# A change to a kernel

A Trainium2 kernel in Tile for eight cores. Each change is traced through the code before it is run; then its result is given, and at the end why.

## The inputs

From the reference program:

~~~python
D_MODEL = 1024
BATCH = 1
SEQ = 1024
DEPTH = 1
D_MIX = D_MODEL
M_HEADS = 4
M_DH = 96
M_W = M_HEADS * M_DH
M_CHUNK = 64
M_CONV = 4
A_HEADS = 6
A_KV = 2
A_DH = 64
A_W = A_HEADS * A_DH
A_KVW = A_KV * A_DH
WINDOW = 128
S_HEADS = 4
S_DH = 64
S_W = S_HEADS * S_DH
S_BLOCK = 128
EPS = 1e-6
SPLITS = (M_W, M_W, M_HEADS, M_HEADS, M_W,
          A_W, A_KVW, A_KVW, A_W,
          S_W, S_W, S_W, S_W)
N_IN = int(sum(SPLITS))
OFFSETS = tuple(int(o) for o in np.cumsum(SPLITS)[:-1])
kernel_name = "hymba_style_mlstm_swa_stickbreak"
_drawn_inputs = setup_float32
def setup_float32(seed: int = 0) -> dict:
    key = jax.random.key(0)
    ks = jax.random.split(key, 20)
    nrm = jax.random.normal
    f32 = jnp.float32
    d = D_MODEL
    return {
        "x": nrm(ks[0], (BATCH, SEQ, d), f32),
        "c": nrm(ks[1], (BATCH, d), f32),
        "w_mod": nrm(ks[2], (DEPTH, d, 3 * d), f32) * (0.5 * d ** -0.5),
        "b_mod": nrm(ks[3], (DEPTH, 3 * d), f32) * 0.02,
        "g_pre": 1.0 + 0.05 * nrm(ks[4], (DEPTH, d), f32),
        "g_post": 1.0 + 0.05 * nrm(ks[5], (DEPTH, d), f32),
        "w_in": nrm(ks[6], (DEPTH, d, N_IN), f32) * d ** -0.5,
        "m_conv_w": nrm(ks[7], (DEPTH, M_CONV, M_W), f32) * M_CONV ** -0.5,
        "m_conv_b": nrm(ks[8], (DEPTH, M_W), f32) * 0.02,
        "m_wq": nrm(ks[9], (DEPTH, M_HEADS, M_DH, M_DH), f32) * M_DH ** -0.5,
        "m_wk": nrm(ks[10], (DEPTH, M_HEADS, M_DH, M_DH), f32) * M_DH ** -0.5,
        "m_b_i": nrm(ks[11], (DEPTH, M_HEADS), f32) * 0.1,
        "m_b_f": 3.0 + 0.5 * nrm(ks[12], (DEPTH, M_HEADS), f32),
        "m_norm_g": 1.0 + 0.05 * nrm(ks[13], (DEPTH, M_W), f32),
        "m_skip": 1.0 + 0.05 * nrm(ks[14], (DEPTH, M_W), f32),
        "a_sinks": nrm(ks[15], (DEPTH, A_HEADS), f32) * 0.5,
        "w_out": nrm(ks[16], (DEPTH, D_MIX, d), f32) * D_MIX ** -0.5,
    }
def setup_float32(seed=0):
    import zlib
    import numpy as np
    out = dict(_drawn_inputs(seed))
    spreads = {}
    factors = {'g_post': 3.543,
     'm_conv_b': 7.75,
     'm_b_i': 200.0,
     'm_norm_g': 5.603,
     'm_skip': 8.0,
     'a_sinks': 140.601}
    for name, (base, spread) in spreads.items():
        noise = np.random.default_rng([zlib.crc32(name.encode()), seed]).standard_normal(out[name].shape)
        drawn = base * np.exp(spread * noise) if base else spread * noise
        out[name] = __import__('jax').numpy.asarray(drawn.astype(out[name].dtype))
    for name, factor in factors.items():
        out[name] = (out[name] * factor).astype(out[name].dtype)
    return out
def setup_inputs():
    return {k: jnp.asarray(v).astype(jnp.bfloat16) for k, v in setup_float32(0).items()}
~~~

## The kernel

This version passes the check below.

~~~python
import numpy as np
import ml_dtypes
import concourse.bass as bass
from concourse import mybir
from concourse.libnrt import PhysicalAddress, logical_to_physical_core_id
from concourse.kernels.custom_comms.operand import get_peer_info
BF = mybir.dt.bfloat16
F32 = mybir.dt.float32
ALU = mybir.AluOpType
ACTF = mybir.ActivationFunctionType
AX = mybir.AxisListType
CORES = ("core_a", "core_b", "hbm")
GROUPS = [list(range(8))]
EPS = 1e-6
SLOPES = [2.0 ** (-8.0 * (n + 1) / 6.0) for n in range(6)]
O_MU, O_MV, O_MI, O_MZ = 0, 384, 768, 776
O_AQ, O_AK, O_AV, O_AZ = 1160, 1544, 1672, 1800
O_SQ, O_SK, O_SV, O_SZ = 2184, 2440, 2696, 2952
def input_shard_spec():
    return {
        "w_mod": (None, None, CORES),
        "b_mod": (None, CORES),
    }
def _peer(arm, r):
    logical = arm.logical - arm.logical % 8 + r
    d = PhysicalAddress.from_phys(logical_to_physical_core_id(logical, arm.node_id_4), node_id=arm.node_id_4)
    mask = get_peer_info(arm.pa, d).peer_dma_mask
    return d, mask, bin(mask).count("1")
def _tables():
    p = np.arange(128)
    tok = 2 * (p % 64) + p // 64
    ident = np.eye(128, dtype=np.float32)
    perm = np.zeros((128, 128), np.float32)
    perm[p, tok] = 1.0
    trin = -(tok[:, None] >= tok[None, :]).astype(np.float32)
    negones = -np.ones((128, 128), np.float32)
    bfc = np.concatenate([ident, trin, negones], axis=1).astype(ml_dtypes.bfloat16)
    smask = np.zeros((2, 128, 4, 128), np.float32)
    mmask = np.zeros((2, 128, 2, 128), np.float32)
    for h in range(2):
        t = 2 * p + h
        for b in range(2):
            s = 128 * b + tok
            smask[h, :, 1 - b] = np.where(s[:, None] < t[None, :], 0.0, -30000.0)
            mmask[h, :, b] = np.where(s[:, None] <= t[None, :], 0.0, -1e30)
        smask[h, :, 2] = smask[h, :, 0]
    f8 = np.ones((8, 144), np.float32)
    f8[:, 0:8] = np.eye(8)
    f8[:, 8:16] = np.triu(np.ones((8, 8)), 1)
    s2 = np.concatenate([tok, tok + 128])
    rel = (128 + tok[:, None] - s2[None, :]).astype(np.float32)
    ok = (rel >= 0) & (rel < 128)
    relt = np.zeros((2, 128, 256), np.float32)
    relt[0] = np.where(ok & (s2[None, :] >= 128), rel, 1e30)
    relt[1] = np.where(ok, rel, 1e30)
    flg = np.zeros((2, 128, 1), np.float32)
    flg[1] = 1.0
    return dict(
        bfc=bfc, perm=perm, f8=f8,
        smask=smask.reshape(2, 128, 512).astype(ml_dtypes.bfloat16),
        mmask=mmask.reshape(2, 128, 256).astype(ml_dtypes.bfloat16),
        relt=relt.astype(ml_dtypes.bfloat16), flg=flg,
    )
def kernel(tc, ins, outs):
    nc = tc.nc
    V, A, P, T, SP = nc.vector, nc.scalar, nc.gpsimd, nc.tensor, nc.sync
    out = outs[0]
    tabs = {k: nc.inline_tensor(v, name="tab_" + k) for k, v in _tables().items()}
    pid = nc.partition_id()
    h = nc.snap(pid % 2, min_val=0, max_val=1)
    prv = nc.snap((pid + 7) % 8, min_val=0, max_val=7)
    nz = nc.snap((pid + 7) // 8, min_val=0, max_val=1)
    with tc.sbuf_pool(name="sb", bufs=1) as sb, tc.psum_pool(name="ps", bufs=1) as pp:
        def tile(shape, dt, name, bufs=1, tag=None):
            return sb.tile(shape, dt, name=name, tag=tag or name, bufs=bufs)
        cnt = [0]
        def pst(shape, dt=F32, tag="mm", bufs=None):
            cnt[0] += 1
            return pp.tile(shape, dt, name=f"{tag}{cnt[0]}", tag=tag, bufs=bufs or {"mm": 3, "x": 2, "acc": 1}[tag])
        def after(b, a):
            b, a = getattr(b, "ins", b), getattr(a, "ins", a)
            tc.add_manual_dep(b, a.name, mybir.DependencyInfo(mybir.DependencyClass.NoSync, mybir.DependencyReason.DATA), reason="order")
            return b
        ms = tc.manual_schedule()
        ms.__enter__()
        zer = tile([128, 128], BF, "zer")
        zer5 = tile([128, 512], BF, "zer5")
        V.memset(zer5[:], 0.0)
        V.memset(zer[:], 0.0)
        xb2 = tile([128, 2, 1024], BF, "xb2")
        rowsA = tile([11, 128], BF, "rowsA")
        rowsG = tile([8, 128], BF, "rowsG")
        r8 = lambda ap: ap.rearrange("o (j p) -> (o j) p", p=128)
        ccol = tile([128, 8], BF, "ccol")
        wm = tile([128, 8, 384], BF, "wm")
        wmv = ins["w_mod"][0].rearrange("(p k) c -> p k c", k=8)
        bfc = tile([128, 384], BF, "bfc")
        ident, trin, negones = bfc[:, 0:128], bfc[:, 128:256], bfc[:, 256:384]
        A.dma_start(out=ccol[:], in_=ins["c"].rearrange("o (p k) -> (o p) k", k=8))
        A.dma_start(out=wm[:, 0:4], in_=wmv[:, 0:4])
        A.dma_start(out=wm[:, 4:8], in_=wmv[:, 4:8])
        A.preload_act_table_set("silu_and_others")
        P.dma_start(out=rowsA[8:11], in_=r8(ins["b_mod"]))
        P.dma_start(out=rowsA[0:8], in_=r8(ins["g_pre"]))
        rowsB = tile([28, 96], BF, "rowsB")
        P.dma_start(out=rowsB[0:16], in_=ins["m_conv_w"][0].rearrange("k (g c) -> (k g) c", c=96))
        P.dma_start(out=rowsB[16:20], in_=ins["m_conv_b"].rearrange("o (g c) -> (o g) c", c=96))
        P.dma_start(out=rowsB[20:24], in_=ins["m_norm_g"].rearrange("o (g c) -> (o g) c", c=96))
        P.dma_start(out=rowsB[24:28], in_=ins["m_skip"].rearrange("o (g c) -> (o g) c", c=96))
        P.dma_start(out=rowsG[:], in_=r8(ins["g_post"]))
        wi = ins["w_in"][0].rearrange("(k p) c -> p k c", p=128)
        bulk = []
        def bulk_dma(o, i):
            size = 2 if o.dtype == BF else 4
            for n_ in o.shape:
                size *= n_
            d = SP.dma_start(out=o, in_=i)
            ahead = 0
            for d0, s0 in reversed(bulk):
                if ahead >= 680000:
                    tc.add_manual_dep(d.ins, d0.ins.name, mybir.DependencyInfo(mybir.DependencyClass.Sync, mybir.DependencyReason.DATA), reason="bulk depth")
                    break
                ahead += s0
            bulk.append((d, size))
        def xload(b, who):
            xv = ins["x"][0, bass.ds(who * 128, 128)].rearrange("(t h) d -> h t d", h=2)
            for hh in range(2):
                bulk_dma(xb2[64 * hh:64 * hh + 64, b], xv[hh])
        xload(1, pid)
        bulk_dma(bfc[:], tabs["bfc"][:, :])
        xload(0, prv)
        def wload(name, c0, n, parts=2, tag=None):
            w = tile([128, 8, n], BF, name, tag=tag)
            st = 8 // parts
            for a in range(parts):
                bulk_dma(w[:, st * a:st * a + st], wi[:, st * a:st * a + st, c0:c0 + n])
            return w
        bif = tile([128, 2, 4], BF, "bif")
        P.dma_start(out=bif[:, 0], in_=ins["m_b_i"][0:1, :].partition_broadcast(128).rearrange("p o f -> p (o f)"))
        P.dma_start(out=bif[:, 1], in_=ins["m_b_f"][0:1, :].partition_broadcast(128).rearrange("p o f -> p (o f)"))
        wG = wload("wG", O_MI, 8, 1)
        wS = wload("wS", O_SQ, 512, 8)
        flg = tile([128, 1], F32, "flg")
        bulk_dma(flg[:], tabs["flg"][bass.ds(nz, 1)].rearrange("o p c -> (o p) c"))
        f8 = tile([8, 144], F32, "f8")
        bulk_dma(f8[:], tabs["f8"][:, :])
        ident8, stril8, ones8 = f8[:, 0:8], f8[:, 8:16], f8[:, 16:144]
        erow = f8[:, 16:144]
        perm = tile([128, 128], F32, "perm")
        bulk_dma(perm[:], tabs["perm"][:, :])
        wMu = wload("wMu", O_MU, 384, 4)
        smask = tile([128, 4, 128], BF, "smask")
        bulk_dma(smask[:], tabs["smask"][bass.ds(h, 1)].rearrange("o p (b t) -> (o p) b t", b=4))
        wSv = wload("wSv", O_SV, 256, 2)
        wqk = tile([96, 2, 4, 96], BF, "wqk")
        bulk_dma(wqk[:, 0], ins["m_wq"][0].rearrange("g d e -> d g e"))
        bulk_dma(wqk[:, 1], ins["m_wk"][0].rearrange("g d e -> d g e"))
        wMv = wload("wMn", O_MV, 384, 4)
        mmask = tile([128, 2, 128], BF, "mmask")
        bulk_dma(mmask[:], tabs["mmask"][bass.ds(h, 1)].rearrange("o p (b t) -> (o p) b t", b=2))
        wA = wload("wA", O_AQ, 640, 4)
        relt = tile([128, 256], BF, "relt")
        bulk_dma(relt[:], tabs["relt"][bass.ds(nz, 1)].rearrange("o p c -> (o p) c"))
        snk = tile([128, 6], BF, "snk")
        bulk_dma(snk[:], ins["a_sinks"][0:1, :].partition_broadcast(128).rearrange("p o f -> p (o f)"))
        wZm = wload("wZm", O_MZ, 384, 4)
        wZs = wload("wZs", O_SZ, 256, 2)
        wZa = wload("wZa", O_AZ, 384, 4, "wMn")
        wo = ins["w_out"][0]
        wo_as = tile([128, 5, 1024], BF, "wo_as")
        wo_m = tile([96, 4, 1024], BF, "wo_m")
        wov = wo[384:1024].rearrange("(b p) d -> p b d", p=128)
        wov2 = wo[0:384].rearrange("(g p) d -> p g d", p=96)
        for gg in range(0, 4, 2):
            bulk_dma(wo_m[:, gg:gg + 2], wov2[:, gg:gg + 2])
        for b in range(0, 5, 2):
            bulk_dma(wo_as[:, b:min(b + 2, 5)], wov[:, b:min(b + 2, 5)])
        epsc = tile([128, 1], F32, "epsc")
        V.memset(epsc[:], EPS)
        onesr = tile([128, 128], F32, "onesr")
        V.memset(onesr[:], 1.0)
        onesb = tile([128, 128], BF, "onesb")
        V.memset(onesb[:], 1.0)
        vMs = tile([128, 8, 97], BF, "vMs")
        V.memset(vMs[:, :, 96:97], 1.0)
        moda = tile([128, 8, 3], F32, "moda")
        gMs, gMr = [tile([128, 8, 2], F32, n) for n in ("gMs", "gMr")]
        qkMs, qkMr = [tile([96, 8, 192], BF, n) for n in ("qkMs", "qkMr")]
        vMr = tile([128, 8, 97], BF, "vMr")
        qkSs, qkSr = [tile([64, 8, 192], BF, n) for n in ("qkSs", "qkSr")]
        vSs, vSr = [tile([128, 8, 64], BF, n) for n in ("vSs", "vSr")]
        ymS, ymr = [tile([96, 8, 64], BF, n) for n in ("ymS", "ymr")]
        ysS, ysr = [tile([128, 8, 64], BF, n) for n in ("ysS", "ysr")]
        shared = [moda, gMr, qkMr, vMr, qkSr, vSr, ymr, ysr]
        cc_ctx = tc.collective(replica_groups=GROUPS, shared_outs=[s_[:] for s_ in shared], sems=8)
        cc = cc_ctx.__enter__()
        def coll(k, out_ap, in_ap, **pat):
            inc = cc.remote_dma_broadcast_einops(out_ap, in_ap, remote_sem=cc.sems[k], **pat)
            trig = cc.last_trigger
            cc.wait_inc(cc.sems[k], inc, acquire=[out_ap])
            return trig
        A2A = dict(rearrange="R p S f -> S p R f")
        def keep_warm(n):
            warm = pst([128, 512], tag="acc")
            for _ in range(n):
                T.matmul(warm[:], zer[:], zer5[:], start=True, stop=True, skip_group_check=True)
        keep_warm(8)
        A.activation(ccol[:], ccol[:], ACTF.Silu)
        A.preload_act_table_set("natural_log_exp_and_others")
        mps = pst([128, 3])
        for i in range(3):
            for k in range(8):
                T.matmul(mps[:, i:i + 1], wm[:, k, 128 * i:128 * (i + 1)], ccol[:, k:k + 1], start=(k == 0), stop=(k == 7))
        tps = pst([128, 11], BF)
        T.transpose(tps[:], rowsA[:], ident[0:11, 0:11])
        colA = tile([128, 11], BF, "colA")
        V.tensor_copy(colA[:], tps[:])
        junk = tile([128, 1024], BF, "junk")
        ssx = tile([128, 2], F32, "ssx")
        rx = tile([128, 2], F32, "rx")
        xn = tile([128, 2, 1024], BF, "xn")
        xps = [pst([128, 2, 8, 128], BF, tag="x") for _ in range(2)]
        KD = 5
        modm = tile([128, 3], F32, "modm")
        hT = tile([128, 8, 2, 128], BF, "hT")
        gs = tile([128, 8], F32, "gs")
        modf = moda[:].rearrange("p r f -> p (r f)")
        def norm1(b):
            A.activation(junk[:], xb2[:, b], ACTF.Square, accum_out=ssx[:, b:b + 1])
            A.activation(rx[:, b:b + 1], ssx[:, b:b + 1], ACTF.Ln, bias=epsc[:], scale=1.0 / 1024)
            A.activation(rx[:, b:b + 1], rx[:, b:b + 1], ACTF.Exp, scale=-0.5)
        def norm2(b):
            V.tensor_scalar(xn[:, b], xb2[:, b], rx[:, b:b + 1], None, ALU.mult)
        def norm3(b, tiles):
            for k in range(8):
                T.transpose(tiles[k], xn[:, b, 128 * k:128 * (k + 1)], ident)
        def modulate(b, tiles, ks, act):
            for k in ks:
                if act:
                    A.activation(hT[:, k, b], tiles[k], ACTF.Identity, bias=modf[:, k:k + 1], scale=gs[:, k:k + 1])
                else:
                    V.tensor_scalar(hT[:, k, b], tiles[k], gs[:, k:k + 1], modf[:, k:k + 1], ALU.mult, ALU.add)
        V.tensor_tensor(modm[:], mps[:], colA[:, 8:11], ALU.add)
        norm1(1)
        tpb = pst([96, 28], BF)
        T.transpose(tpb[:], rowsB[:], ident[0:28, 0:28])
        colB = tile([96, 28], F32, "colB")
        V.tensor_copy(colB[:], tpb[:])
        tpg = pst([128, 8], BF)
        T.transpose(tpg[:], rowsG[:], ident[0:8, 0:8])
        colG = tile([128, 8], BF, "colG")
        V.tensor_copy(colG[:], tpg[:])
        keep_warm(5)
        cdiag = tile([96, 4, 4, 96], BF, "cdiag")
        cw = colB[:, 0:16].rearrange("p (k g) -> p g k", k=4)
        def cdiags(gg):
            P.tensor_tensor(cdiag[:, gg], ident[0:96, 0:96].unsqueeze(1).to_broadcast([96, 4, 96]), cw[:, gg].unsqueeze(2).to_broadcast([96, 4, 96]), ALU.mult)
        tl = [[xps[k // KD][:, 1 - b, k % KD] for k in range(8)] for b in range(2)]
        coll(0, moda[:], modm[:], repeat="R p f -> S p R f")
        V.tensor_scalar(xn[:, 1], xb2[:, 1], rx[:, 1:2], None, ALU.mult)
        norm3(1, tl[1])
        norm1(0)
        cdiags(0)
        keep_warm(5)
        V.scalar_tensor_tensor(gs[:], modf[:, 8:16], 1.0, colA[:, 0:8], ALU.add, ALU.mult)
        modulate(1, tl[1], range(0, KD), False)
        modulate(1, tl[1], range(KD, 8), True)
        def proj(ps, lhs, rhs):
            for k in range(8):
                T.matmul(ps, lhs(k), rhs(k), start=(k == 0), stop=(k == 7))
        own = lambda k: hT[:, k, 1]
        both = lambda k: hT[:, k].rearrange("p b t -> p (b t)")
        gh = lambda ap: ap.rearrange("p (g h) f -> p g h f", h=2)
        S = {}
        hU = tile([128, 8, 2, 66], BF, "hU")
        def prev_t():
            norm3(0, tl[0])
        def g_proj():
            psg = pst([128, 8])
            proj(psg[:], own, lambda k: wG[:, k])
            gsrc = psg[:].rearrange("p (q g) -> p g q", q=2).unsqueeze(2).to_broadcast([128, 4, 2, 2])
            bsrc = bif[:].rearrange("p q g -> p g q").unsqueeze(2).to_broadcast([128, 4, 2, 2])
            V.tensor_tensor(gh(gMs[:]), gsrc, bsrc, ALU.add)
            coll(1, gMr[:], gMs[:], **A2A)
        def mv_proj():
            S["n"] = psn = pst([128, 384])
            proj(psn[:], own, lambda k: wMv[:, k])
        def mv_evict():
            A.copy(gh(vMs[:])[:, :, 0, 0:96], S["n"][:].rearrange("p (g w) -> p g w", g=4))
        def hu_own():
            V.tensor_copy(hU[:, :, :, 2:66], hT[:, :, 1].rearrange("p k (q t) -> p k q t", q=2))
        def prev_d():
            modulate(0, tl[0], range(0, KD), False)
        def prev_a():
            modulate(0, tl[0], range(KD, 8), True)
        def hu_halo():
            V.tensor_scalar(hU[:, :, :, 0:2], hT[:, :, 0].rearrange("p k (q t) -> p k q t", q=2)[:, :, :, 62:64], flg[:], None, ALU.mult)
        qkv = qkSs[:].rearrange("p (b e h) f -> p b e h f", e=2, h=2)
        def sq_proj():
            S["sq"] = psq_ = pst([128, 2, 128])
            for b in range(2):
                proj(psq_[:, b], lambda k: wS[:, k, 128 * b:128 * b + 128], own)
        def sk_proj():
            S["sk"] = psk_ = pst([128, 2, 128])
            for b in range(2):
                proj(psk_[:, b], lambda k: wS[:, k, 256 + 128 * b:256 + 128 * b + 128], own)
        def sq_evict():
            for e in range(2):
                rows = slice(64 * e, 64 * e + 64)
                A.copy(qkv[:, :, e, :, 128:192], S["sq"][rows].rearrange("p b (h t) -> p b h t", h=2))
        def sk_evict():
            for e in range(2):
                rows = slice(64 * e, 64 * e + 64)
                V.tensor_scalar(qkv[:, :, e, 0, 0:128], S["sk"][rows], 0.125, None, ALU.mult)
            V.tensor_copy(gh(qkSs[:])[:, :, 1, 0:128], gh(qkSs[:])[:, :, 0, 0:128])
            coll(4, qkSr[:], qkSs[:], **A2A)
        def sv_proj():
            S["sv"] = psv = pst([128, 256])
            proj(psv[:], own, lambda k: wSv[:, k])
        def sv_evict():
            A.copy(gh(vSs[:]), S["sv"][:].rearrange("p (g w) -> p g w", g=4).unsqueeze(2).to_broadcast([128, 4, 2, 64]))
            coll(5, vSr[:], vSs[:], **A2A)
        NP = 4
        PW = 1024 // NP
        zts = [tile([128, 7, PW], BF, f"zt{q}", tag=("wS", "zt1", "zt2", "zt3")[q]) for q in range(NP)]
        yf = tile([8, 128], F32, "yf")
        yc = tile([8, 128], F32, "yc")
        li = tile([8, 128], F32, "li")
        nlf = tile([8, 128], F32, "nlf")
        nB = tile([8, 128], F32, "nB")
        av_ = tile([8, 128], F32, "av_")
        Mg = tile([8, 128], F32, "Mg")
        nBh = tile([8, 64], F32, "nBh")
        Mh = tile([8, 64], F32, "Mh")
        blk = tile([8, 8, 64], F32, "blk")
        msc = tile([1, 9], F32, "msc")
        mm_ = tile([8, 64], F32, "mm_")
        Mrow = tile([128, 4, 128], F32, "Mrow")
        acol = tile([128, 12], F32, "acol")
        emn = tile([128, 4], F32, "emn")
        argd = tile([128, 2, 4, 128], F32, "argd", tag="xn")
        half_t = lambda ap: ap.rearrange("r (t q) -> r q t", q=2)[:, bass.ds(h, 1), :].rearrange("r o t -> r (o t)")
        def gate0():
            S["g"] = gps = pst([8, 2, 128])
            for q in range(2):
                T.matmul(gps[:, q], gMr[:, :, q], perm[:], start=True, stop=True)
        def gate1():
            gps = S["g"]
            A.activation(yc[:], gps[:, 1], ACTF.Exp, scale=-1.0)
            A.activation(yc[:], yc[:], ACTF.Ln, bias=1.0)
            V.tensor_scalar(yf[:], gps[:, 1], -1.0, None, ALU.mult)
            V.tensor_copy(li[:], gps[:, 0])
            V.memset(msc[:, 0:1], 0.0)
        def gate2():
            V.scalar_tensor_tensor(nlf[:], yf[:], 40.0, yc[:], ALU.max, ALU.min)
            V.tensor_tensor_scan(nB[:], ones8, nlf[:], 0.0, ALU.mult, ALU.add)
            ops_ = pst([8, 1])
            T.matmul(ops_[:], stril8, nB[:, 127:128], start=True, stop=True)
            V.scalar_tensor_tensor(av_[:], nB[:], ops_[:], li[:], ALU.add, ALU.add)
            V.tensor_tensor_scan(Mg[:], ones8, av_[:], -1e30, ALU.mult, ALU.max)
            V.tensor_scalar(nBh[:], half_t(nB[:]), ops_[:], None, ALU.add)
        def gate3():
            mps1 = pst([1, 8])
            T.matmul(mps1[:], Mg[:, 127:128], ident8, start=True, stop=True)
            V.tensor_tensor_scan(msc[:, 1:9], ones8[0:1, 0:8], mps1[:], 0.0, ALU.mult, ALU.max)
        def gate4():
            mps2 = pst([8, 1])
            T.matmul(mps2[:], msc[:, 0:8], onesr[0:1, 0:1], start=True, stop=True)
            V.tensor_scalar(Mh[:], half_t(Mg[:]), mps2[:], None, ALU.max)
            V.tensor_tensor(mm_[:], Mh[:], nBh[:], ALU.subtract)
        def gate5():
            V.tensor_tensor(blk[:], Mh[:].unsqueeze(1).to_broadcast([8, 8, 64]), ident8.unsqueeze(2).to_broadcast([8, 8, 64]), ALU.mult)
            mrp = pst([128, 8, 64])
            T.matmul(mrp[:].rearrange("p r t -> p (r t)"), erow[:, 0:128], blk[:].rearrange("p r t -> p (r t)"), start=True, stop=True)
            aps = pst([128, 16])
            for q in range(2):
                T.matmul(aps[64 * q:64 * q + 64, 0:8], av_[:].rearrange("r (t q) -> r q t", q=2)[:, q], ident8, start=True, stop=True)
                T.matmul(aps[64 * q:64 * q + 64, 8:12], mm_[:], ident8.rearrange("k (i q) -> k q i", q=2)[:, q], start=True, stop=True)
            A.copy(Mrow[:].rearrange("p i t -> p (i t)"), mrp[:].rearrange("p r t -> p (r t)"))
            V.tensor_copy(acol[:], aps[:, 0:12])
            V.tensor_scalar(emn[:], acol[:, 8:12], -1.0, 40.0, ALU.mult, ALU.min)
        def gate6():
            for b in range(2):
                V.scalar_tensor_tensor(argd[:, b], Mrow[:], -1.0, mmask[:, b].unsqueeze(1).to_broadcast([128, 4, 128]), ALU.mult, ALU.add)
        uT = tile([96, 4, 3, 66], BF, "uT")
        cu = tile([96, 4, 128], BF, "cu")
        cue = tile([96, 4, 128], F32, "cue")
        U = {}
        def u_head(gg):
            if gg % 2 == 0:
                U[gg // 2] = pst([96, 2, 2, 66])
            proj(U[gg // 2][:, gg % 2], lambda k: wMu[:, k, 96 * gg:96 * gg + 96], lambda k: hU[:, k])
        def u_evict(b):
            A.copy(uT[:, 2 * b:2 * b + 2, 0:2], U[b][:])
        def u_shift():
            V.tensor_copy(uT[:, :, 2, 0:65], uT[:, :, 0, 1:66])
        def conv(b):
            if b == 0:
                U["c"] = psc = pst([96, 4, 128])
                T.matmul(psc[:], rowsB[:], ident[0:28, 16:20].unsqueeze(2).to_broadcast([28, 4, 128]), start=True, stop=False, skip_group_check=True)
            psc = U["c"]
            for gg in (2 * b, 2 * b + 1):
                for kk in range(4):
                    o = 2 + (kk - 3) // 2
                    c = (kk + 1) % 2
                    T.matmul(psc[:, gg], cdiag[:, gg, kk], uT[:, gg, c:c + 2, o:o + 64], start=False, stop=(kk == 3), skip_group_check=True)
        def conv_act():
            A.activation(cue[:], U["c"][:], ACTF.Exp, scale=-1.0)
            A.activation(cue[:], cue[:], ACTF.Ln, bias=1.0)
            A.activation(cue[:], cue[:], ACTF.Exp, scale=-1.0)
        def conv_fin():
            V.tensor_tensor(cu[:], U["c"][:], cue[:], ALU.mult)
        def qk_mm():
            U["q"] = pst([96, 4, 128])
            U["k"] = pst([96, 4, 128])
            for gg in range(4):
                T.matmul(U["q"][:, gg], wqk[:, 0, gg], cu[:, gg], start=True, stop=True)
            for gg in range(4):
                T.matmul(U["k"][:, gg], wqk[:, 1, gg], cu[:, gg], start=True, stop=True)
        def qk_evict():
            A.activation(gh(qkMs[:])[:, :, :, 128:192], U["q"][:].rearrange("p g (h t) -> p g h t", h=2), ACTF.Identity, scale=float(96 ** -0.5))
        def qk_evict2():
            V.tensor_copy(gh(qkMs[:])[:, :, 0, 0:128], U["k"][:])
            V.tensor_copy(gh(qkMs[:])[:, :, 1, 0:128], gh(qkMs[:])[:, :, 0, 0:128])
            coll(3, qkMr[:], qkMs[:], **A2A)
        JC = {}
        GRP = {}
        LAYOUT = (((7, 6, 5, 4), (0, 128, 256, 512), None), ((3, 2), (0, 512), 384), ((1, 0), (0, 512), 512))
        spt = {}
        accs = tile([128, 2, 512], BF, "accs")
        p76 = tile([128, 128], BF, "p76")
        vS2 = tile([128, 8, 2, 64], BF, "vS2")
        Ats = {}
        def st_z(gi):
            js, offs, w = LAYOUT[gi]
            X = pst([128, 1024], tag="x")
            for j, o in zip(js, offs):
                c0 = 128 * (j // 2)
                JC[j] = (X, o, c0, 512 - c0)
            view = lambda ap: ap[:, 0:768] if w is None else ap.rearrange("p (b c) -> p b c", b=2)[:, :, 0:w]
            GRP[gi] = (js, X, view)
            if gi == 0:
                T.matmul(X[:, 0:512], ident, smask[:].rearrange("p b t -> p (b t)"), start=True, stop=False, skip_group_check=True)
            for j in js:
                _, o, c0, n = JC[j]
                T.matmul(X[:, o:o + n], qkSr[:, j, 0:128], qkSr[:, c0 // 64:8, 128:192], start=(j <= 4), stop=False, skip_group_check=True)
                if j <= 4:
                    T.matmul(X[:, o:o + 128], ident, smask[:, 1 - j % 2], start=False, stop=False, skip_group_check=True)
        def st_e(gi):
            js, X, view = GRP[gi]
            S["e", gi] = e1 = tile([128, 1024], F32, "e1", bufs=2)
            A.activation(view(e1[:]), view(X[:]), ACTF.Exp)
            A.activation(view(e1[:]), view(e1[:]), ACTF.Ln, bias=1.0)
        def st_sp(gi):
            js, X, view = GRP[gi]
            sp = tile([128, 1024], BF, f"sp{gi}")
            V.scalar_tensor_tensor(view(sp[:]), view(X[:]), 40.0, view(S["e", gi][:]), ALU.max, ALU.min)
            for j in js:
                spt[j] = sp[:, JC[j][1]:JC[j][1] + JC[j][3]]
        def ones_mm(j, rhs, c0):
            X, o, jc0, n = JC[j]
            d = c0 - jc0
            T.matmul(X[:, o + d:o + n], negones, rhs, start=False, stop=False, skip_group_check=True)
        def st_t(gi):
            js, X, view = GRP[gi]
            for j in js:
                _, o, c0, n = JC[j]
                T.matmul(X[:, o:o + n], trin, spt[j], start=False, stop=False, skip_group_check=True)
            if gi == 0:
                V.tensor_tensor(p76[:], spt[7], spt[6], ALU.add)
                ones_mm(6, spt[7], 384)
                ones_mm(4, spt[5], 256)
                ones_mm(5, p76[:], 384)
                ones_mm(4, p76[:], 384)
            elif gi == 1:
                ones_mm(2, spt[3], 128)
                ones_mm(3, accs[:, 0, 256:512], 256)
                ones_mm(2, accs[:, 0, 256:512], 256)
            else:
                ones_mm(0, spt[1], 0)
                ones_mm(1, accs[:, 1, 128:512], 128)
                ones_mm(0, accs[:, 1, 128:512], 128)
        def st_acc(gi):
            if gi == 0:
                V.tensor_tensor(accs[:, 0, 256:512], spt[5], spt[4], ALU.add)
                V.tensor_tensor(accs[:, 0, 384:512], accs[:, 0, 384:512], p76[:], ALU.add)
            else:
                V.tensor_tensor(accs[:, 1, 128:512], spt[3], spt[2], ALU.add)
                V.tensor_tensor(accs[:, 1, 256:512], accs[:, 1, 256:512], accs[:, 0, 256:512], ALU.add)
        def st_a(gi):
            js, X, view = GRP[gi]
            Ats[gi] = tile([128, 1024], BF, "At", bufs=2)
            A.activation(view(Ats[gi][:]), view(X[:]), ACTF.Exp)
        def st_v(gi):
            js, X, view = GRP[gi]
            if gi == 0:
                S["av"] = pst([128, 512], tag="acc")
                T.matmul(S["av"][:], zer[:], zer5[:], start=True, stop=False, skip_group_check=True)
            for j in js:
                _, o, c0, n = JC[j]
                T.matmul(S["av"][:, c0:512], vS2[:, j].rearrange("p d c -> p (d c)"), Ats[gi][:, o:o + n], start=False, stop=(j == 0), skip_group_check=True)
        def vm_send():
            P.tensor_copy(gh(vMs[:])[:, :, 1, 0:96], gh(vMs[:])[:, :, 0, 0:96])
            coll(2, vMr[:], vMs[:], **A2A)
        def zt_clear(q):
            P.memset(zts[q][:], 0.0)
        def st_vdup():
            P.tensor_copy(vS2[:], vSr[:].unsqueeze(2).to_broadcast([128, 8, 2, 64]))
        def st_out():
            A.copy(ysS[:].rearrange("p r t -> p (r t)"), S["av"][:])
            coll(7, ysr[:], ysS[:], **A2A)
        Pm = {}
        ssm = tile([128, 4], F32, "ssm")
        dab = tile([128, 4], F32, "dab")
        jk2 = tile([128, 96], F32, "jk2")
        hn = tile([128, 4, 96], BF, "hn")
        def ml_d(j):
            c0 = 128 * (j // 2)
            n = 512 - c0
            S["D", j] = D = tile([128, 512], F32, "D", bufs=3)
            A.activation(D[:, 0:128], argd[:, j % 2, j // 2], ACTF.Exp, bias=acol[:, j:j + 1])
            if n > 128:
                A.activation(D[:, 128:n], Mrow[:].rearrange("p i t -> p (i t)")[:, c0 + 128:512], ACTF.Exp, bias=acol[:, j:j + 1], scale=-1.0)
        def ml_p(j):
            c0 = 128 * (j // 2)
            n = 512 - c0
            ps = pst([128, 512])
            T.matmul(ps[:, 0:n], qkMr[:, j, 0:128], qkMr[:, c0 // 64:8, 128:192], start=True, stop=True)
            Pm[j] = tile([128, 512], BF, f"Pm{j}")
            V.tensor_tensor(Pm[j][:, c0:512], ps[:, 0:n], S["D", j][:, 0:n], ALU.mult)
        def ml_num(i):
            if i == 0:
                S["num"] = pst([128, 4, 97])
            num = S["num"]
            for j in range(2 * i + 2):
                T.matmul(num[:, i], Pm[j][:, 128 * i:128 * i + 128], vMr[:, j], start=(j == 0), stop=(j == 2 * i + 1))
        def ml_norm():
            num = S["num"]
            for i in range(4):
                A.activation(jk2[:], num[:, i, 0:96], ACTF.Square, accum_out=ssm[:, i:i + 1])
        def ml_norm2():
            num = S["num"]
            V.tensor_copy(dab[:], num[:, :, 96])
            V.scalar_tensor_tensor(dab[:], dab[:], -1.0, dab[:], ALU.mult, ALU.max)
            V.tensor_tensor(dab[:], dab[:], emn[:], ALU.max)
            V.tensor_tensor(dab[:], dab[:], dab[:], ALU.mult)
            V.tensor_scalar(dab[:], dab[:], EPS, None, ALU.mult)
        def ml_norm3():
            V.scalar_tensor_tensor(ssm[:], ssm[:], 1.0 / 96, dab[:], ALU.mult, ALU.add)
            A.activation(ssm[:], ssm[:], ACTF.Ln)
            A.activation(ssm[:], ssm[:], ACTF.Exp, scale=-0.5)
        def ml_out():
            V.tensor_tensor(hn[:], S["num"][:, :, 0:96], ssm[:].unsqueeze(2).to_broadcast([128, 4, 96]), ALU.mult)
        def ml_out2():
            hps = pst([96, 4, 128], BF)
            for i in range(4):
                T.transpose(hps[:, i], hn[:, i], ident)
            V.tensor_copy(ymS[:].rearrange("p r t -> p (r t)"), hps[:].rearrange("p i t -> p (i t)"))
            coll(6, ymr[:], ymS[:], **A2A)
        qA = tile([128, 3, 128], BF, "qA")
        kA = tile([128, 2, 256], BF, "kA")
        avN = tile([128, 2, 128], BF, "avN")
        snf = tile([128, 6], F32, "snf")
        Sf = tile([128, 6, 256], F32, "Sf", tag="wMu")
        mx = tile([128, 6], F32, "mx")
        sbias = tile([128, 6, 256], F32, "sbias", tag="wm")
        ngm = tile([128, 6], F32, "ngm")
        es = tile([128, 6], F32, "es")
        Pa = tile([128, 6, 256], BF, "Pa")
        sums = tile([128, 6], F32, "sums")
        PT = tile([128, 6, 2, 128], BF, "PT")
        ya = tile([128, 3, 128], BF, "ya")
        def sw_q():
            S["swq"] = psq = pst([128, 3, 128])
            for b in range(3):
                proj(psq[:, b], lambda k: wA[:, k, 128 * b:128 * b + 128], own)
        def sw_qe():
            A.activation(qA[:], S["swq"][:], ACTF.Identity, scale=0.125)
        def sw_k():
            S["swk"] = psk = pst([128, 256])
            proj(psk[:], lambda k: wA[:, k, 384:512], both)
        def sw_ke():
            for kv in range(2):
                V.tensor_copy(kA[64 * kv:64 * kv + 64, kv], S["swk"][64 * kv:64 * kv + 64])
            for kv in range(2):
                V.tensor_copy(kA[64 - 64 * kv:128 - 64 * kv, kv], kA[64 * kv:64 * kv + 64, kv])
        def sw_v():
            S["swv"] = psav = pst([128, 2, 128])
            for b in range(2):
                proj(psav[:, b], lambda k: hT[:, k, b], lambda k: wA[:, k, 512:640])
        def sw_ve():
            A.copy(avN[:], S["swv"][:])
        def sw_s(n):
            b, e = n // 2, n % 2
            ps = pst([128, 256])
            rows = slice(64 * e, 64 * e + 64)
            T.matmul(ps[:], qA[rows, b], kA[rows, n // 3], start=True, stop=True)
            V.tensor_tensor_reduce(Sf[:, n], ps[:], sbias[:, n], 1.0, snf[:, n:n + 1], ALU.add, ALU.max, mx[:, n:n + 1])
        def sw_b(n):
            P.tensor_scalar(sbias[:, n], relt[:], float(-SLOPES[n]), None, ALU.mult)
        def sw_max0():
            V.tensor_copy(snf[:], snk[:])
        def sw_max2():
            V.tensor_scalar(ngm[:], mx[:], -1.0, None, ALU.mult)
            V.tensor_tensor(es[:], snf[:], mx[:], ALU.subtract)
        def sw_e(a):
            for n in range(3 * a, 3 * a + 3):
                A.activation(Pa[:, n], Sf[:, n], ACTF.Exp, bias=ngm[:, n:n + 1], accum_out=sums[:, n:n + 1])
            if a:
                A.activation(es[:], es[:], ACTF.Exp)
        def sw_n():
            V.tensor_tensor(sums[:], sums[:], es[:], ALU.add)
            V.reciprocal(sums[:], sums[:])
        def sw_t(b):
            S["tp", b] = tp = pst([128, 2, 2, 128], BF)
            for e in range(2):
                for kb in range(2):
                    T.transpose(tp[:, e, kb], Pa[:, 2 * b + e, 128 * kb:128 * kb + 128], ident)
        def sw_te(b):
            (A.copy if b == 0 else V.tensor_copy)(PT[:, 2 * b:2 * b + 2], S["tp", b][:])
        yan = tile([128, 6, 64], BF, "yan")
        def sw_v2():
            psa = pst([128, 6, 64])
            for n in range(6):
                kv = n // 3
                for kb in range(2):
                    T.matmul(psa[:, n], PT[:, n, kb], avN[:, kb, 64 * kv:64 * kv + 64], start=(kb == 0), stop=(kb == 1))
            S["psa"] = psa
        def sw_y():
            V.tensor_tensor(yan[:], S["psa"][:], sums[:].unsqueeze(2).to_broadcast([128, 6, 64]), ALU.mult)
        def sw_o():
            S["ya"] = psb = pst([128, 3, 128], BF, tag="acc")
            for b in range(3):
                T.transpose(psb[:, b], yan[:, 2 * b:2 * b + 2].rearrange("p n d -> p (n d)"), ident)
        zM = tile([96, 4, 128], BF, "zM")
        zA = tile([128, 3, 128], BF, "zA")
        zS = tile([128, 2, 128], BF, "zS")
        skc = tile([96, 4, 128], BF, "skc")
        ngz = tile([96, 4, 128], BF, "ngz")
        skz = tile([96, 4, 128], BF, "skz")
        ym = tile([96, 4, 128], BF, "ym")
        ys = tile([128, 2, 128], BF, "ys")
        def z_proj(name, shape, w, n, m):
            S[name] = ps = pst(shape)
            for b in range(n):
                proj(ps[:, b], lambda k: w[:, k, m * b:m * b + m], own)
        def z_act(name, shape):
            S[name, "e"] = e = tile(shape, F32, name + "e")
            A.activation(e[:], S[name][:], ACTF.Exp, scale=-1.0)
            A.activation(e[:], e[:], ACTF.Ln, bias=1.0)
            A.activation(e[:], e[:], ACTF.Exp, scale=-1.0)
        def z_fin(name, z):
            V.tensor_tensor(z[:], S[name][:], S[name, "e"][:], ALU.mult)
        def sk_pre():
            P.tensor_tensor(skc[:], cu[:], colB[:, 24:28].unsqueeze(2).to_broadcast([96, 4, 128]), ALU.mult)
        def ya_fin():
            V.tensor_tensor(ya[:], S["ya"][:], zA[:], ALU.mult)
        def emn_exp():
            A.activation(emn[:], emn[:], ACTF.Exp)
        def ym_pre():
            V.tensor_tensor(skz[:], skc[:], zM[:], ALU.mult)
            V.tensor_tensor(ngz[:], zM[:], colB[:, 20:24].unsqueeze(2).to_broadcast([96, 4, 128]), ALU.mult)
        def ym_fin():
            V.tensor_tensor(ym[:], ymr[:].rearrange("p (g h) t -> p g (h t)", h=2), ngz[:], ALU.mult)
            V.tensor_tensor(ym[:], ym[:], skz[:], ALU.add)
        def ys_fin():
            for e in range(2):
                rows = slice(64 * e, 64 * e + 64)
                yv = ysr[rows].rearrange("p (b e h) t -> p b e h t", e=2, h=2)[:, :, e]
                V.tensor_tensor(ys[rows].rearrange("p b (h t) -> p b h t", h=2), yv, zS[rows].rearrange("p b (h t) -> p b h t", h=2), ALU.mult)
        ggc = tile([128, 8], F32, "ggc")
        ggr = tile([128, 1024], F32, "ggr")
        dg = tile([128, 8, 128], BF, "dg")
        def gg_pre():
            P.tensor_tensor(ggc[:], modf[:, 16:24], colG[:], ALU.mult)
            for j in range(8):
                P.tensor_scalar(dg[:, j], ident, ggc[:, j:j + 1], None, ALU.mult)
        def gg_row(half):
            S["gg", half] = ps = pst([128, 512])
            T.matmul(ps[:], onesb[:], dg[:, 4 * half:4 * half + 4].rearrange("p j c -> p (j c)"), start=True, stop=True)
        def gg_evict(half):
            A.copy(ggr[:, 512 * half:512 * half + 512], S["gg", half][:])
        fin = tile([128, 1024], BF, "fin")
        so = tile([128, 2], F32, "so")
        ro = tile([128, 1], F32, "ro")
        yg = tile([128, 1024], F32, "yg", tag="wm")
        first = [True, True]
        def o_alloc():
            S["po"] = [pst([128, 512], tag="x") for _ in range(2)]
        def out_mm(items, halves, last):
            po = S["po"]
            for half in halves:
                for n_, (l, r) in enumerate(items):
                    T.matmul(po[half][:], l, r[:, 512 * half:512 * half + 512], start=first[half], stop=(last and n_ == len(items) - 1), skip_group_check=True)
                    first[half] = False
        def o_m(halves=(0, 1), last=False):
            out_mm([(ym[:, gg], wo_m[:, gg]) for gg in range(4)], halves, last)
        def o_s(halves=(0, 1), last=False):
            out_mm([(ys[:, b], wo_as[:, 3 + b]) for b in range(2)], halves, last)
        def o_a(halves=(0, 1), last=False):
            out_mm([(ya[:, b], wo_as[:, b]) for b in range(3)], halves, last)
        def zM_proj():
            z_proj("zM", [96, 4, 128], wZm, 4, 96)
        def zS_proj():
            z_proj("zS", [128, 2, 128], wZs, 2, 128)
        def zA_proj():
            z_proj("zA", [128, 3, 128], wZa, 3, 128)
        def zM_act():
            z_act("zM", [96, 4, 128])
        def zS_act():
            z_act("zS", [128, 2, 128])
        def zA_act():
            z_act("zA", [128, 3, 128])
        def zM_fin():
            z_fin("zM", zM)
        def zS_fin():
            z_fin("zS", zS)
        def zA_fin():
            z_fin("zA", zA)
        norm2(0)
        g_proj()
        hu_own()
        cdiags(1)
        sq_proj()
        prev_t()
        prev_d()
        prev_a()
        hu_halo()
        sk_proj()
        sq_evict()
        sk_evict()
        cdiags(2)
        gate0()
        gate1()
        u_head(0)
        u_head(1)
        cdiags(3)
        u_evict(0)
        gate2()
        u_head(2)
        gate3()
        u_head(3)
        u_evict(1)
        gate4()
        st_z(0)
        st_e(0)
        u_shift()
        sv_proj()
        sv_evict()
        gate5()
        conv(0)
        conv(1)
        conv_act()
        keep_warm(1)
        st_z(1)
        gg_pre()
        mv_proj()
        mv_evict()
        vm_send()
        conv_fin()
        st_e(1)
        sk_pre()
        st_vdup()
        qk_mm()
        st_sp(0)
        qk_evict()
        qk_evict2()
        sw_b(0)
        sw_b(1)
        sw_b(2)
        sw_b(3)
        sw_b(4)
        sw_b(5)
        zt_clear(0)
        st_t(0)
        gate6()
        st_acc(0)
        st_a(0)
        ml_d(0)
        st_sp(1)
        keep_warm(2)
        sw_k()
        sw_ke()
        st_t(1)
        st_acc(1)
        st_z(2)
        ml_d(1)
        st_v(0)
        sw_q()
        st_e(2)
        sw_qe()
        st_a(1)
        sw_max0()
        sw_s(0)
        sw_s(1)
        st_sp(2)
        ml_p(0)
        st_v(1)
        ml_d(2)
        ml_d(3)
        ml_p(1)
        ml_p(2)
        st_t(2)
        sw_v()
        sw_ve()
        st_a(2)
        ml_p(3)
        gg_row(0)
        gg_evict(0)
        sw_s(2)
        ml_d(4)
        ml_p(4)
        ml_d(5)
        sw_s(3)
        ml_p(5)
        st_v(2)
        ml_d(7)
        st_out()
        zt_clear(1)
        ml_d(6)
        sw_s(4)
        ml_p(6)
        ml_p(7)
        emn_exp()
        ml_num(0)
        ml_num(1)
        ml_num(2)
        ml_num(3)
        sw_s(5)
        ml_norm2()
        ml_norm()
        ml_norm3()
        sw_max2()
        ml_out()
        sw_e(0)
        zt_clear(2)
        zt_clear(3)
        zM_proj()
        sw_e(1)
        zM_act()
        zS_proj()
        sw_n()
        ml_out2()
        zS_act()
        sw_t(0)
        keep_warm(2)
        sw_te(0)
        keep_warm(3)
        zM_fin()
        ym_pre()
        sw_t(1)
        sw_te(1)
        sw_t(2)
        sw_te(2)
        zS_fin()
        zA_proj()
        zA_act()
        sw_v2()
        sw_y()
        gg_row(1)
        gg_evict(1)
        sw_o()
        ys_fin()
        o_alloc()
        o_s()
        ym_fin()
        zA_fin()
        o_m()
        ya_fin()
        o_a((0,), True)
        po = S["po"]
        o_a((1,), True)
        A.activation(junk[:, 0:512], po[0][:], ACTF.Square, accum_out=so[:, 0:1])
        A.activation(junk[:, 512:1024], po[1][:], ACTF.Square, accum_out=so[:, 1:2])
        V.tensor_tensor(yg[:, 0:512], po[0][:], ggr[:, 0:512], ALU.mult)
        V.tensor_tensor(ro[:], so[:, 0:1], so[:, 1:2], ALU.add)
        A.activation(ro[:], ro[:], ACTF.Ln, bias=epsc[:], scale=1.0 / 1024)
        A.activation(ro[:], ro[:], ACTF.Exp, scale=-0.5)
        V.tensor_tensor(yg[:, 512:1024], po[1][:], ggr[:, 512:1024], ALU.mult)
        for q in range(NP):
            cs = slice(PW * q, PW * q + PW)
            V.scalar_tensor_tensor(fin[:, cs], yg[:, cs], ro[:], xb2[:, 1, cs], ALU.mult, ALU.add)
        cc_ctx.__exit__(None, None, None)
        ms.__exit__(None, None, None)
        with tc.collective(replica_groups=GROUPS, shared_outs=[z_[:] for z_ in zts], sems=NP) as cf:
            for arm in tc.SwitchCoreId([mybir.EngineType.Pool], n=128):
                r = arm.logical % 8
                if r != 0:
                    d, mask, _ = _peer(arm, 0)
                    for q in range(NP):
                        cf.remote_dma(zts[q][:, r - 1], fin[:, PW * q:PW * q + PW], remote_sem=cf.sems[q], pid=d.pnc, routing_id=d.rid, dma_engine_mask=mask)
                else:
                    cf.wait_entry_barrier(synchronizes=[])
                    total = sum(_peer(arm, q)[2] for q in range(1, 8))
                    for q in range(NP):
                        cf.wait_inc(cf.sems[q], total, acquire=[zts[q][:]])
        ov = out[0].rearrange("(r t h) d -> h t r d", r=8, h=2)
        for q in range(NP):
            cs = slice(PW * q, PW * q + PW)
            if q % 2 == 0:
                cs2 = slice(PW * q, PW * q + 2 * PW)
                SP.dma_start(out=ov[0][:, 0, cs2], in_=fin[0:64, cs2])
                A.dma_start(out=ov[1][:, 0, cs2], in_=fin[64:128, cs2])
            SP.dma_start(out=ov[0][:, 1:8, cs], in_=zts[q][0:64])
            A.dma_start(out=ov[1][:, 1:8, cs], in_=zts[q][64:128])
~~~

## The check

Each version is built for the chip and then run in the instruction-level simulator with its race detector on. The run must end, and the outputs must be finite and agree with the reference within bounds. A version can fail by a data race, a semaphore race, a deadlock, NaN or inf, wrong values, a read of memory that it has not written, or a refusal by the build. The simulator fills memory that was never written with NaN and refuses most reads of bytes that still belong to an earlier tile. Tile gives a tile its slot at its first write; tiles of one tag take their slots in the order in which the code first writes them, while other ready work may be reordered; a deadlock over slots is found when the kernel is built. The race detector takes semaphore waits and drains, with what follows from them, as order. Queue order serves between TensorE's matmuls and transposes, except in the row-tile case below; on another engine it does not order a compute instruction's write after an earlier compute instruction's read, whatever the distance. It also counts as data races, when nothing orders them, two engines on one PSUM bank and 32-partition quadrant, reads included; two matmuls from different row tiles of one tiling mode into one bank and quadrant; and two Pool instructions in which different Q7 cores both read or both write the same 16 partitions, the cores being counted from each operand's start partition. A wait on an engine's compute instruction covers its earlier compute instructions. Most reads of SBUF or PSUM bytes last written under another tensor's name are refused, padding included.

## Change 1, to the kernel above

~~~diff
--- before.py
+++ after.py
@@ -742,131 +742,127 @@
         u_head(3)
         u_evict(1)
         gate4()
+        u_shift()
         st_z(0)
         st_e(0)
-        u_shift()
+        conv(0)
+        gate5()
+        conv(1)
+        conv_act()
         sv_proj()
         sv_evict()
-        gate5()
-        conv(0)
-        conv(1)
-        conv_act()
-        keep_warm(1)
         st_z(1)
-        gg_pre()
+        st_sp(0)
+        st_t(0)
+        st_acc(0)
+        st_e(1)
+        conv_fin()
+        sw_max0()
+        qk_mm()
+        st_a(0)
         mv_proj()
         mv_evict()
         vm_send()
-        conv_fin()
-        st_e(1)
-        sk_pre()
         st_vdup()
-        qk_mm()
-        st_sp(0)
-        qk_evict()
-        qk_evict2()
         sw_b(0)
         sw_b(1)
         sw_b(2)
+        qk_evict()
+        st_sp(1)
+        qk_evict2()
         sw_b(3)
         sw_b(4)
         sw_b(5)
-        zt_clear(0)
-        st_t(0)
-        gate6()
-        st_acc(0)
-        st_a(0)
-        ml_d(0)
-        st_sp(1)
-        keep_warm(2)
-        sw_k()
-        sw_ke()
         st_t(1)
         st_acc(1)
         st_z(2)
+        st_a(1)
+        gate6()
+        st_e(2)
+        sw_k()
+        st_v(0)
+        sw_ke()
+        sw_q()
+        ml_d(0)
+        st_sp(2)
+        sw_qe()
+        st_v(1)
+        st_t(2)
         ml_d(1)
-        st_v(0)
-        sw_q()
-        st_e(2)
-        sw_qe()
-        st_a(1)
-        sw_max0()
+        ml_p(0)
         sw_s(0)
+        st_a(2)
+        ml_p(1)
         sw_s(1)
-        st_sp(2)
-        ml_p(0)
-        st_v(1)
+        zt_clear(0)
+        gg_pre()
+        sk_pre()
+        zM_proj()
         ml_d(2)
+        sw_v()
+        st_v(2)
+        zM_act()
+        st_out()
+        sw_s(2)
         ml_d(3)
-        ml_p(1)
+        sw_s(3)
         ml_p(2)
-        st_t(2)
-        sw_v()
+        ml_num(0)
         sw_ve()
-        st_a(2)
         ml_p(3)
-        gg_row(0)
-        gg_evict(0)
-        sw_s(2)
+        ml_num(1)
         ml_d(4)
+        sw_s(4)
+        ml_d(5)
+        sw_s(5)
         ml_p(4)
-        ml_d(5)
-        sw_s(3)
         ml_p(5)
-        st_v(2)
+        sw_max2()
+        ml_num(2)
+        ml_d(6)
         ml_d(7)
-        st_out()
-        zt_clear(1)
-        ml_d(6)
-        sw_s(4)
+        emn_exp()
         ml_p(6)
         ml_p(7)
-        emn_exp()
-        ml_num(0)
-        ml_num(1)
-        ml_num(2)
         ml_num(3)
-        sw_s(5)
+        zM_fin()
         ml_norm2()
         ml_norm()
+        sw_e(0)
         ml_norm3()
-        sw_max2()
         ml_out()
-        sw_e(0)
-        zt_clear(2)
-        zt_clear(3)
-        zM_proj()
         sw_e(1)
-        zM_act()
+        ml_out2()
         zS_proj()
+        ym_pre()
         sw_n()
-        ml_out2()
+        zA_proj()
         zS_act()
         sw_t(0)
-        keep_warm(2)
         sw_te(0)
-        keep_warm(3)
-        zM_fin()
-        ym_pre()
         sw_t(1)
         sw_te(1)
         sw_t(2)
         sw_te(2)
+        zA_act()
         zS_fin()
-        zA_proj()
-        zA_act()
         sw_v2()
         sw_y()
+        gg_row(0)
+        gg_evict(0)
         gg_row(1)
         gg_evict(1)
+        zA_fin()
         sw_o()
+        zt_clear(1)
+        zt_clear(2)
+        zt_clear(3)
         ys_fin()
         o_alloc()
         o_s()
         ym_fin()
-        zA_fin()
+        ya_fin()
         o_m()
-        ya_fin()
         o_a((0,), True)
         po = S["po"]
         o_a((1,), True)
~~~

### Trace

1. Hunk inventory, in diff order; all of it reorders calls, and `keep_warm(1)`, `(2)`, `(2)`, `(3)` are removed.
 - `u_shift` goes before `st_z(0)`; `conv(0)`, `gate5`, `conv(1)`, `conv_act` go before `sv_proj` (uT, psc, mrp, aps; tag "mm").
 - `st_sp(0)`, `st_t(0)`, `st_acc(0)` go before `st_e(1)` (X0, accs, p76, e1).
 - `sw_max0`, `qk_mm`, `st_a(0)` go before `mv_proj` (snf, At, "mm").
 - `st_a(1)`, `gate6`, `st_e(2)`, `sw_k`, `st_v(0)`, `ml_d`, `ml_p`, `sw_s` are interleaved differently (tag D bufs 3, "x", "acc").
 - `zt_clear(0)`, `gg_pre`, `sk_pre` go later; `zM_proj`, `zM_act` go much earlier.
 - `ml_num(0..2)` are spread between `ml_p` calls.
 - `sw_e(0)`, `zS_proj`, `zA_proj`, `gg_row(0)`, `zt_clear(1..3)`, `ya_fin` move in the tail.

2. Call census. Every function of the old list is still called exactly once: `ml_d` and `ml_p` 0..7, `sw_s` and `sw_b` 0..5, `zt_clear` 0..3, `ml_num` 0..3, three z triples. No buffer loses its writer.

3. Does "mm" (3 banks) ever need a fourth live tile?
 - `conv(0)` opens psc (1); `gate5` adds mrp and aps (3), both evicted inside it; `sv_proj` (2), evicted.
 - `conv_fin` frees psc; `qk_mm` opens q, k (2); `mv_proj` makes 3, and `mv_evict` frees it; `qk_evict` and `qk_evict2` free the rest.
 - `sw_k`, `sw_q`: one at a time. `ml_p(0)`, `sw_s(0)`, `ml_p(1)`, `sw_s(1)` are each consumed at once.
 - `zM_proj` (1, held to `zM_fin`), `sw_v` (2), then `sw_s(2)`, `sw_s(3)`, `ml_p(2)` each third and read inside the function. `ml_num(0)` makes zM, swv, num = 3; `sw_ve` follows before `ml_p(3)`, so 3 again. Later calls have zM, num, ps = 3.
 - After `zM_fin`: num until `ml_out`, then hps, zS, zA = 2, each `sw_t` third with its `sw_te` next. psa after `zS_fin`: 2.
 The peak is 3, and no tile's eviction stands behind a fourth allocation.

4. "x" (two 2-bank slots): `st_z(0)`, `st_z(1)` take both after the hT modulations. `st_z(2)` needs X0 dead; its last access is `A.activation(view(Ats[gi][:]), view(X[:]), ACTF.Exp)` in `st_a(0)`, now well earlier. `o_alloc` follows `st_a(1)` and `st_a(2)`. "acc": warm tiles end before `st_v(0)`; `st_out` reads the accumulator before `sw_o`. 3 + 4 + 1 banks is still 8.

5. SBUF rotation. D: D0, D1 are consumed by `ml_p(0)`, `ml_p(1)` before D2, D3; D4, D5 are read before `ml_d(6)`, `ml_d(7)`. At has two: the third write in `st_a(2)` follows `st_v(0)`. e1: the third in `st_e(2)` follows `st_sp(0)`. argd takes xn's slot after `norm3(0)`; zts[0] takes wS after `sk_proj`; yg follows `sw_s(5)`'s read of sbias.

6. Forward slot wait: wZa shares "wMn" with wMv, so its SP DMA waits for `mv_proj`. Does anything ahead of `mv_proj` now need a later SP load? `sw_max0` needs snk, `qk_mm` wqk, `st_t(0)` trin; all are queued before wZa. Behind wZa are only wo_m and wo_as, used in the tail. No cycle forms.

7. Data before reads. `conv` has `u_shift` and `cdiags` first; `qk_mm` and `sk_pre` follow `conv_fin`; `st_t(1)` reads accs[:, 0] after `st_acc(0)`, `st_t(2)` reads accs[:, 1] after `st_acc(1)`; `st_v(0)` follows `st_vdup`; `ml_d(0)` follows `gate6`; `sw_s(0)` follows `sw_qe`, `sw_ke`, `sw_b`, `sw_max0`; `sw_e(0)` follows `sw_max2`; `ml_norm2` follows `emn_exp`; `ym_pre` follows `zM_fin` and `sk_pre`; `ya_fin` follows `sw_o` and `zA_fin`; `gg_row(0)` follows `gg_pre`.

8. Written bits. Does `gate5` between `conv(0)` and `conv(1)` disturb psc? The Trainium skill's PSUM page limits a `first_mm` clear to its own bank; mrp and aps are in other banks. For num, `start=(j == 0)` clears the bank's bits, but earlier i columns are finished and clearing keeps their data. Nobody reads num before `ml_num(3)`.

9. Races. Row tiles: `sw_s` with rows 0 and 64 writes separate tiles, and a slot passes on only after the V read. Pool operands all start at partition 0, so cores keep their own 16 partitions. Cross-engine reads of one bank (zM by ACT then V) are tracked dependencies. The collective order 0, 1, 4, 5, 2, 3, 7, 6 is unaltered, so `st_vdup` waits only on a send already issued. The moved `zt_clear` calls all precede the last collective, which names zts in `shared_outs`.

10. Weighing: no fault was met. The riskiest place is the long-lived zM bank with swv and num; `sw_ve()` right after `ml_num(0)` closes it. The forecast is a pass.

Verdict before the run: it passes the check (chance of passing: 90 in 100).

### Result

The version passed the check.

## Why change 1 passed

A near version read memory that it had not written, or went out of bounds:

~~~text
concourse.bass_interp.WorkerFailure: Worker process crashed during simulation: 1 (exit code 1), 2 (exit code 1), 4 (exit code 1), 5 (exit code 1), 6 (exit code 1), 7 (exit code 1), 8 (exit code 1)
Worker 1 raised RuntimeError: Attempt to read data for sbuf tensor uT_417 (id: 85) accessed memory that's partially uninitialized
(The other workers' errors are in this exception's `raised`, and on stderr.)
~~~

From that version to this one:

~~~diff
--- before.py
+++ after.py
@@ -743,4 +743,5 @@
         u_evict(1)
         gate4()
+        u_shift()
         st_z(0)
         st_e(0)
~~~

The change moves `u_shift` and `conv` together, and the place most easily broken is the third plane of `uT`. `u_evict` writes only `uT[:, 2 * b:2 * b + 2, 0:2]`, planes 0 and 1. Plane 2 has one writer, `V.tensor_copy(uT[:, :, 2, 0:65], uT[:, :, 0, 1:66])` in `u_shift`.

`conv` reads `uT[:, gg, c:c + 2, o:o + 64]`. For kk = 0, 1, 2, 3 the pair (c, o) is (1, 0), (0, 1), (1, 1), (0, 2). With c = 1 the read covers planes 1 and 2, plane 2 at columns 0 to 64 over the two trips, which is what `u_shift` writes.

The near version has the same list without the added `u_shift()` line. The old call after `st_e(0)` is gone as well, so nothing writes plane 2. Its message, sbuf tensor `uT_417` "partially uninitialized", fits: planes 0 and 1 are written, plane 2 is not. The message does not name the reading instruction; it is likely the kk = 0 matmul of `conv(0)`.

In this version `u_shift()` stands after `u_evict(1)` and `gate4()` and ahead of `conv(0)`, so its source is complete and Tile orders the matmuls after the copy. The rule, no read of unwritten memory, comes from the check and the message. The chip was not run.

The trace in hindsight. The forecast was right. Step 7 decided it with "`conv` has `u_shift` and `cdiags` first", and step 2 supported it with "No buffer loses its writer". Neither worked out which planes of `uT` each `kk` reads.

Recounted: "mm" peaks at 3 banks, 3 + 4 + 1 is 8, and the collective order 0, 1, 4, 5, 2, 3, 7, 6 is the same in both versions. The pass settles, for the simulator, the riskiest place named in step 10, the zM bank held beside swv and num, and the slot wait of wZa in step 6. No step rested on left-out lines.

To carry over. When a schedule of calls is reordered, check that each moved writer is still called, and that it stands before its first reader; for a tile filled by several functions, do so plane by plane against the reader's slices.
